# A change to a kernel

A Trainium2 kernel in Tile. Each change is traced through the code before it is run; then its result is given, and at the end why.

## The inputs

From the reference program:

~~~python
D_MODEL = 1024
BATCH = 1
SEQ = 1024
DEPTH = 1
ATT_HEADS = 4
ATT_QK_DIM = 64
ATT_V_DIM = 2 * ATT_QK_DIM
ATT_WIDTH = ATT_HEADS * ATT_V_DIM
Q_BLOCK = 128
NEG_LOGIT = -1e30
REL_BUCKETS = 32
REL_MAX_DIST = 128
LRU_WIDTH = 512
LRU_BLOCKS = 8
LRU_BLOCK_W = LRU_WIDTH // LRU_BLOCKS
LRU_CONV = 4
LRU_C = 8.0
SC_WIDTH = 512
SC_CONV = 3
CF_WIDTH = 512
CF_CONV = 31
N_BRANCH = 4
BRANCH_WIDTH = 512
FFN_HIDDEN = -(-8 * D_MODEL // (3 * 256)) * 256
PLE_DIM = 256
EPS = 1e-6
IN_WIDTHS = (ATT_WIDTH, ATT_WIDTH, ATT_WIDTH,
             LRU_WIDTH, LRU_WIDTH,
             SC_WIDTH, SC_WIDTH, SC_WIDTH,
             CF_WIDTH, CF_WIDTH,
             N_BRANCH * D_MODEL)
IN_TOTAL = sum(IN_WIDTHS)
kernel_name = "hybrid_parallel_gated_mixers"
_first_inputs = setup_inputs
_narrow_inputs = setup_inputs
~~~

The reference program's inputs, by name, type and shape:

~~~text
x: float32 [1, 1024, 1024]
p: float32 [1, 1, 1024, 256]
rel_bias: float32 [32, 4]
g_pre_mix: float32 [1, 1024]
w_in: float32 [1, 1024, 9216]
att_lambda: float32 [1, 4, 64]
att_subnorm_g: float32 [1, 128]
lru_conv_w: float32 [1, 4, 512]
lru_conv_b: float32 [1, 512]
lru_wa: float32 [1, 8, 64, 64]
lru_ba: float32 [1, 8, 64]
lru_wx: float32 [1, 8, 64, 64]
lru_bx: float32 [1, 8, 64]
lru_lambda: float32 [1, 512]
sc_conv_w: float32 [1, 3, 512]
cf_conv_w: float32 [1, 31, 512]
cf_conv_b: float32 [1, 512]
cf_ln_g: float32 [1, 512]
cf_ln_b: float32 [1, 512]
gate_b: float32 [1, 4, 1024]
w_branch: float32 [1, 4, 512, 1024]
w_o: float32 [1, 1024, 1024]
g_post_mix: float32 [1, 1024]
g_pre_ffn: float32 [1, 1024]
w_ffn_in: float32 [1, 1024, 5632]
w_ffn_out: float32 [1, 2816, 1024]
g_post_ffn: float32 [1, 1024]
w_ple_in: float32 [1, 256, 1024]
g_ple: float32 [1, 1024]
w_ple_gate: float32 [1, 1024, 1024]
~~~

## The kernel

This version passes the check below. Parts that the changes do not touch are left out, as marked.

~~~python
import math
from contextlib import ExitStack
import numpy as np
import concourse.bass as bass
import concourse.tile as tile
from concourse import mybir
from concourse.masks import make_identity
from concourse._compat import with_exitstack
F32 = mybir.dt.float32
F32R = mybir.dt.float32r
AF = mybir.ActivationFunctionType
ALU = mybir.AluOpType
AX = mybir.AxisListType.X
P = 128
S = 1024
D = 1024
NK = D // P
NT = S // P
HF = 512
HEADS = 4
BW = 512
NB = BW // P
HID = 2816
CF_K = 31
LAG = 2
NF = HID // P
EPS = 1e-6
LAM_INIT = 0.8 - 0.6 * math.exp(0.0)
C_Q, C_K, C_V, C_LX, C_LG, C_SB, C_SC, C_SX, C_CA, C_CG, C_GATE = [512 * i for i in range(11)]
MASKED = -8e30
U_BUFS, T_BUFS, T2_BUFS, RAW_BUFS, W_BUFS = 38, 6, 8, 2, 2
@with_exitstack
def tile_hybrid_layer(ctx: ExitStack, tc: tile.TileContext, a):
    nc = tc.nc
    x = a["x"][0]
    w_in = a["w_in"][0]
    w_br = a["w_branch"][0]
    cpool = ctx.enter_context(tc.tile_pool(name="cpool", bufs=1))
    up = ctx.enter_context(tc.tile_pool(name="up", bufs=U_BUFS))
    tp = ctx.enter_context(tc.tile_pool(name="tp", bufs=T_BUFS))
    t2 = ctx.enter_context(tc.tile_pool(name="t2", bufs=T2_BUFS))
    wp = ctx.enter_context(tc.tile_pool(name="wp", bufs=W_BUFS))
    gp = ctx.enter_context(tc.tile_pool(name="gp", bufs=2))
    sp = ctx.enter_context(tc.tile_pool(name="sp", bufs=4))
    dram = ctx.enter_context(tc.tile_pool(name="dram", bufs=1, space=bass.MemoryType.DRAM))
    serial = [0]
    def nm(s):
        serial[0] += 1
        return f"{s}_{serial[0]}"
    def utile(shape, dt, s):
        return up.tile(shape, dt, tag="u", name=nm(s))
    def ttile(n, s):
        return tp.tile([P, n], F32, tag="t", name=nm(s))
    def t2tile(s, dt=F32, shape=None):
        return t2.tile(shape or [P, HF], dt, tag="t2", name=nm(s))
    def stile(n, s):
        return sp.tile([P, n], F32, tag=f"s{n}", name=nm(s))
    def split(dst_hi, dst_lo, src):
        nc.scalar.activation(dst_hi, src, AF.Copy)
        nc.vector.tensor_sub(dst_lo, src, dst_hi.bitcast(F32))
    ident = cpool.tile([P, P], F32, name="ident")
    make_identity(nc, ident)
    eps_t = cpool.tile([P, 1], F32, name="eps_t")
    nc.vector.memset(eps_t, EPS)
    warm = cpool.tile([P, 1], F32, name="warm")
    nc.scalar.activation(warm, eps_t, AF.Sqrt)
    def bcast(ap, n, s):
        g = utile([P, n], F32, s)
        nc.scalar.dma_start(g, ap.broadcast_to([P, n]))
        return g
    def rms_scale(ss, n):
        r = stile(1, "rms")
        nc.scalar.activation(r, ss, AF.Sqrt, scale=1.0 / n, bias=eps_t)
        o = stile(1, "rstd")
        nc.vector.reciprocal(o, r)
        return o
    def sumsq(src, junk):
        ss = stile(1, "ss")
        nc.scalar.activation(junk, src, AF.Square, accum_out=ss)
        return ss
    class HalfT:
        def __init__(self, s):
            self.hi = [[utile([P, 2, HF], F32R, s + "h") for _ in range(4)] for _ in range(2)]
            self.lo = [[utile([P, 2, HF], F32R, s + "l") for _ in range(4)] for _ in range(2)]
        def part(self, tab, k, c0, n):
            h = c0 // HF
            return tab[h][k // 2][:, k % 2, c0 - h * HF:c0 - h * HF + n]
        def his(self, k, c0, n):
            return self.part(self.hi, k, c0, n)
        def los(self, k, c0, n):
            return self.part(self.lo, k, c0, n)
    def transpose_in(pool, tag, src, dst, t):
        h, c0 = t // 4, (t % 4) * P
        for b in range(2):
            ps = pool.tile([P, HF], F32, tag=tag, name=nm("tr"))
            for j in range(4):
                k = 4 * b + j
                nc.tensor.transpose(ps[:, j * P:(j + 1) * P], src[:, k * P:(k + 1) * P], ident)
            v = ps.rearrange("p (g j c) -> p g j c", g=2, j=2)
            for g in range(2):
                hi = dst.hi[h][2 * b + g][:, :, c0:c0 + P]
                lo = dst.lo[h][2 * b + g][:, :, c0:c0 + P]
                split(hi, lo, v[:, g])
    def load_w(src, nk=NK):
        raw = wp.tile([P, NK, P], F32, tag="raw", name=nm("raw"), bufs=RAW_BUFS)
        nc.sync.dma_start(raw[:, :nk, :], src.rearrange("(k p) c -> p k c", p=P))
        hi = wp.tile([P, NK, P], F32R, tag="whi", name=nm("whi"))
        lo = wp.tile([P, NK, P], F32R, tag="wlo", name=nm("wlo"))
        split(hi[:, :nk, :], lo[:, :nk, :], raw[:, :nk, :])
        return hi, lo
    def load_row(src, shape):
        raw = wp.tile(shape, F32, tag="raw", name=nm("raw"), bufs=RAW_BUFS)
        nc.sync.dma_start(raw, src)
        hi = utile(shape, F32R, "rwh")
        lo = utile(shape, F32R, "rwl")
        split(hi, lo, raw)
        return hi, lo
    def mm3(ps, triples, start=True, stop=True):
        n = len(triples)
        for i, (lh, ll, rh, rl) in enumerate(triples):
            nc.tensor.matmul(ps, lhsT=lh, rhs=rh, start=start and i == 0, stop=False)
            nc.tensor.matmul(ps, lhsT=lh, rhs=rl, start=False, stop=False)
            nc.tensor.matmul(ps, lhsT=ll, rhs=rh, start=False, stop=stop and i == n - 1)
    def run(steps):
        for f in steps:
            f()
    psA = ExitStack()
    pmm = psA.enter_context(tc.tile_pool(name="pmmA", bufs=2, space=bass.MemoryType.PSUM))
    pta = psA.enter_context(tc.tile_pool(name="ptaA", bufs=2, space=bass.MemoryType.PSUM))
    psc = psA.enter_context(tc.tile_pool(name="pscA", bufs=2, space=bass.MemoryType.PSUM))
    ed = dram.tile([S, D], F32, name="ed")
    def embed():
        steps = []
        def group(ts, cs):
            pe = pmm.tile([P, HF], F32, tag="mm", name=nm("pe"))
            mm3(pe, [(pT[k][0][:, ts], pT[k][1][:, ts], wpi[k][0][:, cs], wpi[k][1][:, cs]) for k in range(2)])
            e = t2tile("e")
            nc.scalar.activation(e, pe, AF.Copy)
            nc.scalar.dma_start(ed[ts, cs], e)
        wpi = [load_row(a["w_ple_in"][0][k * P:(k + 1) * P, :], [P, D]) for k in range(2)]
        pT = [(utile([P, S], F32R, "pTh"), utile([P, S], F32R, "pTl")) for _ in range(2)]
        for t in range(0, NT, 2):
            pt = t2tile("pt").rearrange("p (u c) -> p u c", u=2)
            nc.sync.dma_start(pt, a["p"][0, 0, t * P:(t + 2) * P, :].rearrange("(u p) c -> p u c", p=P))
            ps = psc.tile([P, HF], F32, tag="sc", name=nm("trp"))
            for k in range(2):
                for u in range(2):
                    nc.tensor.transpose(ps[:, (2 * k + u) * P:(2 * k + u + 1) * P], pt[:, u, k * P:(k + 1) * P], ident)
            for k in range(2):
                s = slice(t * P, (t + 2) * P)
                split(pT[k][0][:, s], pT[k][1][:, s], ps[:, 2 * k * P:(2 * k + 2) * P])
        for t in range(NT):
            ts = slice(t * P, (t + 1) * P)
            for c in range(2):
                cs = slice(c * HF, (c + 1) * HF)
                steps.append(lambda ts=ts, cs=cs: group(ts, cs))
        return steps
    v_hi, v_lo = {}, {}
    def load_v(b):
        c = C_V + b * 256
        return [load_row(w_in[q * 512:(q + 1) * 512, c:c + 256].rearrange("(k p) c -> p k c", p=P), [P, 4, 256])
                for q in range(2)]
    def proj_v(b, t, wv):
        if t % 4 == 0:
            v_hi[b, t // 4] = utile([P, 4, 256], F32R, "vh")
            v_lo[b, t // 4] = utile([P, 4, 256], F32R, "vl")
        ps = pmm.tile([P, HF], F32, tag="mm", name=nm("pv"))
        mm3(ps[:, 0:256], [(hT.his(k, t * P, P), hT.los(k, t * P, P), wv[k // 4][0][:, k % 4, :],
                            wv[k // 4][1][:, k % 4, :]) for k in range(NK)])
        split(v_hi[b, t // 4][:, t % 4, :], v_lo[b, t // 4][:, t % 4, :], ps[:, 0:256])
    def proj(col, evac):
        w = []
        ps = {}
        def step(h, part):
            if not w:
                w.extend(load_w(w_in[:, col:col + P]))
            hi, lo = w
            if part == 0:
                ps[h] = pmm.tile([P, HF], F32, tag="mm", name=nm("pz"))
            ks = range(part * 4, part * 4 + 4)
            mm3(ps[h], [(hi[:, k, :], lo[:, k, :], hT.his(k, h * HF, HF), hT.los(k, h * HF, HF)) for k in ks],
                part == 0, part == 1)
            if part == 1:
                evac(h, ps[h])
        return [lambda h=h, part=part: step(h, part) for h in range(2) for part in range(2)]
    def proj_qk(h):
        qs, kh, kl = [None] * 2, [None] * 2, [None]
        own = (slice(0, 64), slice(64, P))
        def evac_q(half, ps):
            s = slice(half * HF, (half + 1) * HF)
            for m in range(2):
                if half == 0:
                    qs[m] = utile([P, S], F32R, "qs")
                r, o = own[m], own[1 - m]
                nc.scalar.activation(qs[m][r, s], ps[r], AF.Copy)
                nc.vector.tensor_sub(qs[m][o, s], ps[r], qs[m][r, s].bitcast(F32))
        def evac_k(half, ps):
            s = slice(half * HF, (half + 1) * HF)
            for m in range(2):
                if half == 0:
                    kh[m] = utile([P, S], F32R, "kh")
                    if m == 1:
                        kl[0] = utile([P, S], F32R, "kl")
            for m in range(2):
                r, o = own[m], own[1 - m]
                nc.scalar.activation(kh[m][r, s], ps[r], AF.Copy)
                nc.scalar.activation(kh[m][o, s], ps[r], AF.Copy)
                nc.vector.tensor_sub(kl[0][r, s], ps[r], kh[m][r, s].bitcast(F32))
        return (qs, kh, kl), proj(C_Q + h * P, evac_q) + proj(C_K + h * P, evac_k)
    def attention(h, qk, fill):
        q_st, k_hi, k_lo = qk
        oall = utile([P, NT, P], F32, "oall")
        s1a = stile(8, "s1a")
        ssa = stile(8, "ssa")
        fill = list(fill)
        n_fill, n_done = len(fill), 0
        def scores(i):
            W = (i + 1) * P
            near = min(W, 256)
            qs = slice(i * P, (i + 1) * P)
            def score(ps, m, c0, c1):
                r = slice(m * 64, (m + 1) * 64)
                nc.tensor.matmul(ps, lhsT=q_st[m][:, qs], rhs=k_hi[m][:, c0:c1], start=True, stop=False)
                nc.tensor.matmul(ps, lhsT=q_st[m][r, qs], rhs=k_lo[0][r, c0:c1], start=False, stop=True)
            b8 = bias8[:, h, 256 - near:256]
            ss = stile(1, "sums")
            pm = []
            def soft(row, mx, m):
                p = ttile(S, "prob")
                nc.scalar.activation(p[:, :W], row, AF.Exp, bias=mx, scale=0.125,
                                     accum_out=s1a[:, i:i + 1] if m == 0 else ss)
                pm.append(p)
            if W <= HF:
                sc = psc.tile([P, 2, HF], F32, tag="sc", name=nm("sc"))
                for m in range(2):
                    score(sc[:, m, :W], m, 0, W)
                nv = sc[:, :, W - near:W]
                nc.vector.tensor_add(nv, nv, b8[:, None, :].broadcast_to([P, 2, near]))
                mx = stile(2, "mx")
                nc.vector.tensor_reduce(mx, sc[:, :, :W], axis=AX, op=ALU.max)
                nc.vector.tensor_scalar(mx, mx, -0.125, None, op0=ALU.mult)
                for m in range(2):
                    soft(sc[:, m, :W], mx[:, m:m + 1], m)
            else:
                for m in range(2):
                    sc = psc.tile([P, 2, HF], F32, tag="sc", name=nm("sc"))
                    score(sc[:, 0, S - W:HF], m, 0, W - HF)
                    score(sc[:, 1, :], m, W - HF, W)
                    row = sc.rearrange("p b c -> p (b c)")[:, S - W:S]
                    nc.vector.tensor_add(row[:, W - near:W], row[:, W - near:W], b8)
                    mx = stile(1, "mx")
                    nc.vector.tensor_reduce(mx, row, axis=AX, op=ALU.max)
                    nc.vector.tensor_scalar(mx, mx, -0.125, None, op0=ALU.mult)
                    soft(row, mx, m)
            rs = stile(1, "rs")
            nc.vector.reciprocal(rs, ss)
            ratio = stile(1, "ratio")
            nc.vector.tensor_scalar(ratio, rs, s1a[:, i:i + 1], neglam, op0=ALU.mult, op1=ALU.mult)
            nc.vector.scalar_tensor_tensor(pm[0][:, :W], in0=pm[1][:, :W], scalar=ratio, in1=pm[0][:, :W],
                                           op0=ALU.mult, op1=ALU.add)
            return pm[0]
        def turn(i, p):
            out = []
            for g0 in range(0, i + 1, 4):
                n = min(4, i + 1 - g0)
                ps = pta.tile([P, HF], F32, tag="ta", name=nm("ptr"))
                for j in range(n):
                    nc.tensor.transpose(ps[:, j * P:(j + 1) * P], p[:, (g0 + j) * P:(g0 + j + 1) * P], ident)
                th = t2tile("pth", F32R)
                tl = t2tile("ptl", F32R)
                split(th[:, :n * P], tl[:, :n * P], ps[:, :n * P])
                out += [(th[:, j * P:(j + 1) * P], tl[:, j * P:(j + 1) * P]) for j in range(n)]
            return out
        def weigh(i, pt):
            av = pta.tile([P, HF], F32, tag="ta", name=nm("av"))
            for kb, (ph, pl) in enumerate(pt):
                hc = slice((h % 2) * P, (h % 2 + 1) * P)
                vh = v_hi[h // 2, kb // 4][:, kb % 4, hc]
                vl = v_lo[h // 2, kb // 4][:, kb % 4, hc]
                nc.tensor.matmul(av[:, 0:P], lhsT=ph, rhs=vh, start=kb == 0, stop=False)
                nc.tensor.matmul(av[:, 0:P], lhsT=ph, rhs=vl, start=False, stop=False)
                nc.tensor.matmul(av[:, 0:P], lhsT=pl, rhs=vh, start=False, stop=kb == i)
            nc.vector.tensor_copy(oall[:, i, :], av[:, 0:P])
            junk = t2tile("junk")
            nc.scalar.activation(junk[:, 0:P], oall[:, i, :], AF.Square, accum_out=ssa[:, i:i + 1])
        prob = {0: scores(0)}
        for i in range(NT):
            if i + 1 < NT:
                prob[i + 1] = scores(i + 1)
            pt = turn(i, prob.pop(i))
            while n_done < n_fill * (i + 1) // NT:
                fill[n_done]()
                n_done += 1
            weigh(i, pt)
        r1 = stile(8, "r1")
        nc.vector.reciprocal(r1, s1a)
        f = stile(8, "f")
        nc.vector.tensor_mul(f, ssa, r1)
        nc.vector.tensor_mul(f, f, r1)
        nc.scalar.activation(f, f, AF.Sqrt, scale=1.0 / P, bias=eps_t)
        f2 = stile(8, "f2")
        nc.vector.reciprocal(f2, f)
        nc.vector.tensor_mul(f2, f2, r1)
        nc.vector.tensor_mul(oall, oall, f2[:, :, None].broadcast_to([P, NT, P]))
        y = utile([P, S], F32, "ya")
        for b in range(2):
            ps = pta.tile([P, HF], F32, tag="ta", name=nm("otr"))
            for j in range(4):
                nc.tensor.transpose(ps[:, j * P:(j + 1) * P], oall[:, 4 * b + j, :], ident)
            nc.scalar.activation(y[:, b * HF:(b + 1) * HF], ps, AF.Copy, scale=sub_g)
        return y
    merged = [None] * NK
    mT = []
    def gates(b, y, first=False, last=False, between=None):
        if last:
            mT.append(HalfT("mT"))
        for d in range(NK):
            gh, gl = load_w(w_in[:, C_GATE + b * D + d * P:C_GATE + b * D + (d + 1) * P])
            bh, bl = load_w(w_br[b][:, d * P:(d + 1) * P], NB)
            if first:
                merged[d] = utile([P, S], F32, "mrg")
            for h in range(2):
                s = slice(h * HF, (h + 1) * HF)
                pg = pmm.tile([P, HF], F32, tag="mm", name=nm("pg"))
                mm3(pg, [(gh[:, k, :], gl[:, k, :], hT.his(k, h * HF, HF), hT.los(k, h * HF, HF)) for k in range(NK)])
                g = gp.tile([P, HF], F32, tag="g", name=nm("gate"))
                nc.scalar.activation(g, pg, AF.Sigmoid, bias=gvec[:, b * NK + d:b * NK + d + 1])
                pb = pmm.tile([P, HF], F32, tag="mm", name=nm("pb"))
                mm3(pb, [(bh[:, k, :], bl[:, k, :], y[k][0][:, s], y[k][1][:, s]) for k in range(NB)])
                if first:
                    nc.vector.tensor_mul(merged[d][:, s], pb, g)
# ... lines 332 to 336 left out
                if between is not None:
                    between(2 * d + h)
    def conv(c, src, name, bias, j, K, t0, n, ops=None):
        def tap(k):
            sh = K - 1 - k
            a0 = max(t0, sh)
            if a0 >= t0 + n:
                return
            o = c[:, a0 - t0:n]
            nc.vector.scalar_tensor_tensor(o, in0=src[:, a0 - sh:t0 + n - sh], scalar=cv(name, j, k), in1=o,
                                           op0=ALU.mult, op1=ALU.add)
        def first():
            if bias is None:
                nc.vector.tensor_scalar(c, src[:, t0:t0 + n], cv(name, j, K - 1), None, op0=ALU.mult)
            else:
                nc.vector.tensor_scalar(c, src[:, t0:t0 + n], cv(name, j, K - 1), cv(bias, j),
                                        op0=ALU.mult, op1=ALU.add)
        return [first] + [lambda k=k: tap(k) for k in range(K - 1)]
    cf_u = []
    def cf_proj():
        def tile_steps(j):
            sg = []
            def evac_g(h, ps):
                if h == 0:
                    cf_u.append(utile([P, S], F32, "cfu"))
                g = t2tile("cfg")
                nc.scalar.activation(g, ps, AF.Sigmoid)
                sg.append(g)
            def evac_a(h, ps):
                nc.vector.tensor_mul(cf_u[j][:, h * HF:(h + 1) * HF], ps, sg[h])
            return proj(C_CG + j * P, evac_g) + proj(C_CA + j * P, evac_a)
        return sum([tile_steps(j) for j in range(NB)], [])
    def cf_conv():
        outs, steps = [], []
        for j in range(NB):
            c = utile([P, S], F32, "cfc")
            steps += conv(c, cf_u[j], "cf_conv_w", "cf_conv_b", j, CF_K, 0, S)
            outs.append(c)
        return outs, steps
    def cf_norm(c):
        y, rstd = [], []
        for h in range(2):
            s = slice(h * HF, (h + 1) * HF)
            mu = pta.tile([P, HF], F32, tag="ta", name=nm("mu"))
            for j in range(NB):
                nc.tensor.matmul(mu, lhsT=ones, rhs=c[j][:, s], start=j == 0, stop=j == NB - 1)
            var = pta.tile([P, HF], F32, tag="tr", name=nm("var"))
            for j in range(NB):
                nc.vector.tensor_sub(c[j][:, s], c[j][:, s], mu)
                sq = t2tile("sq")
                nc.scalar.activation(sq, c[j][:, s], AF.Square)
                nc.tensor.matmul(var, lhsT=ones, rhs=sq, start=j == 0, stop=j == NB - 1)
            sd = t2tile("sd")
            nc.scalar.activation(sd, var, AF.Sqrt, bias=eps_t)
            r = t2tile("rstd")
# ... lines 392 to 401 left out
    def lru():
# ... lines 403 to 409 left out
        for j in range(NB):
            zx = ttile(S, "lzx")
            def evac_x(h, ps):
                nc.scalar.activation(zx[:, h * HF:(h + 1) * HF], ps, AF.Copy)
            run(proj(C_LX + j * P, evac_x))
            gl = []
            def evac_g(h, ps):
                g = t2tile("lgelu")
                nc.scalar.activation(g, ps, AF.Gelu_apprx_tanh)
                gl.append(g)
# ... lines 420 to 422 left out
            for h in range(2):
# ... lines 424 to 426 left out
                pr = pta.tile([P, HF], F32, tag="ta", name=nm("pr"))
                nc.tensor.matmul(pr, lhsT=bds[:, 0, j, :], rhs=xc, start=True, stop=True)
                pi = pta.tile([P, HF], F32, tag="tr", name=nm("pi"))
# ... lines 430 to 447 left out
    def sconv(ys):
        def tile_steps(j):
            cx = ttile(S, "scx")
            y = utile([P, S], F32, "sy")
            ys.append(y)
            cs = []
            def evac_c(h, ps):
                c = t2tile("scc")
                nc.scalar.activation(c, ps, AF.Copy)
                cs.append(c)
            def evac_x(h, ps):
                nc.vector.tensor_mul(cx[:, h * HF:(h + 1) * HF], ps, cs[h])
            def evac_b(h, ps):
                c = t2tile("scv")
                run(conv(c, cx, "sc_conv_w", None, j, 3, h * HF, HF))
                nc.vector.tensor_mul(y[:, h * HF:(h + 1) * HF], ps, c)
            return proj(C_SC + j * P, evac_c) + proj(C_SX + j * P, evac_x) + proj(C_SB + j * P, evac_b)
        return [lambda j=j: tile_steps(j) for j in range(NB)]
    def split_all(ys):
        out = []
        for y in ys:
            hi, lo = utile([P, S], F32R, "ysh"), utile([P, S], F32R, "ysl")
            for h in range(2):
                s = slice(h * HF, (h + 1) * HF)
                split(hi[:, s], lo[:, s], y[:, s])
            out.append((hi, lo))
        return out
    def load_x(t):
        xt = utile([P, D], F32, "xt")
        nc.sync.dma_start(xt, x[t * P:(t + 1) * P, :])
        return xt
    tab = cpool.tile([P, 8], F32, name="tab")
    nc.scalar.dma_start(tab[0:32, 0:4], a["rel_bias"])
    nc.scalar.dma_start(tab[0:32, 4:8], a["rel_bias"][31:32, :].broadcast_to([32, 4]))
    hot = t2tile("hot")
    nc.scalar.dma_start(hot[0:32, 0:384], a["bucket_hot"])
    xts = [load_x(0)]
    g_bc = bcast(a["g_pre_mix"], D, "g_pre_mix")
    xts += [load_x(t) for t in range(1, 4)]
    hT = HalfT("hT")
    qk = {}
    qk[0], st = proj_qk(0)
    wv = None
    for t in range(NT):
        xt = xts[t]
        xn = ttile(D, "xn")
        r = rms_scale(sumsq(xt, xn), D)
        nc.vector.scalar_tensor_tensor(xn, in0=xt, scalar=r, in1=g_bc, op0=ALU.mult, op1=ALU.mult)
        transpose_in(pta, "ta", xn, hT, t)
        if t == 1:
            wv = load_v(0)
            xts += [load_x(u) for u in range(4, NT)]
        if t >= 1:
            proj_v(0, t - 1, wv)
        if t == 5:
            run(st[0:2] + st[4:6])
    proj_v(0, NT - 1, wv)
    run(st[2:4] + st[6:8])
    embed_steps = embed()
    tdf = stile(4, "tdf")
    nc.vector.tensor_sub(tdf[0:32], tab[0:32, 0:4], tab[0:32, 4:8])
    nc.vector.tensor_scalar(tdf[0:32], tdf[0:32], 8.0, None, op0=ALU.mult)
    trep = t2tile("trep").rearrange("p (h c) -> p h c", c=P)
    nc.vector.tensor_copy(trep[0:32], tdf[0:32, :, None].broadcast_to([32, HEADS, P]))
    bscr = dram.tile([P, HEADS, 384], F32, name="bscr")
    for g in range(2):
        rv = ttile(768, "rv").rearrange("p (h c) -> p h c", c=384)
        nc.vector.memset(rv[:, :, 256:384], MASKED)
        ps = psc.tile([P, 2, HF], F32, tag="sc", name=nm("pb"))
        for u in range(2):
            nc.tensor.matmul(ps[:, u, 0:384], lhsT=trep[0:32, 2 * g + u, :], rhs=hot[0:32, 0:384], start=True, stop=True)
        nc.vector.tensor_copy(rv[:, :, 0:256], ps[:, :, 0:256])
        nc.scalar.dma_start(bscr[:, 2 * g:2 * g + 2, :], rv)
    bias8 = utile([P, HEADS, 256], F32, "bias8")
    skew = bass.AP(tensor=bscr.tensor, offset=bscr.offset + 127, ap=[[HEADS * 384 - 1, P], [384, HEADS], [1, 256]])
    nc.scalar.dma_start(bias8, skew)
    vecs = [("lru_conv_w", 4), ("lru_conv_b", 1), ("lru_ba", 1), ("lru_bx", 1), ("lru_lambda", 1),
            ("sc_conv_w", 3), ("cf_conv_w", 31), ("cf_conv_b", 1), ("cf_ln_g", 1), ("cf_ln_b", 1)]
    rows = t2tile("rows")
    nc.vector.memset(rows, 0.0)
    pos, r0 = {}, 0
    for name, n in vecs:
        src = a[name]
        if name in ("lru_ba", "lru_bx"):
            src = src.rearrange("o b w -> o (b w)")
        elif n > 1:
            src = src[0]
        nc.scalar.dma_start(rows[r0:r0 + n, :], src)
        pos[name] = r0
        r0 += n
    NV = r0
    rows2 = t2tile("rows2")
    nc.vector.memset(rows2[:, :P], 0.0)
    nc.scalar.dma_start(rows2[0:32, 0:P], a["gate_b"][0].rearrange("b (d c) -> (b d) c", c=P))
    nc.scalar.dma_start(rows2[32:33, 0:P], a["att_subnorm_g"])
    cvec = cpool.tile([P, 4, NV], F32, name="cvec")
    ps = psc.tile([P, HF], F32, tag="sc", name=nm("tr"))
    for j in range(4):
        nc.tensor.transpose(ps[:, j * P:(j + 1) * P], rows[:, j * P:(j + 1) * P], ident)
    nc.vector.tensor_copy(cvec, ps.rearrange("p (j c) -> p j c", c=P)[:, :, 0:NV])
    gvec = cpool.tile([P, 33], F32, name="gvec")
    ps = psc.tile([P, HF], F32, tag="sc", name=nm("tr"))
    nc.tensor.transpose(ps[:, 0:P], rows2[:, 0:P], ident)
    nc.vector.tensor_copy(gvec, ps[:, 0:33])
    sub_g = cpool.tile([P, 1], F32, name="sub_g")
    nc.vector.tensor_scalar(sub_g, gvec[:, 32:33], 1.0 - LAM_INIT, None, op0=ALU.mult)
    def cv(name, j, k=0):
        return cvec[:, j, pos[name] + k:pos[name] + k + 1]
    lv = t2tile("lv")
    nc.scalar.dma_start(lv[:, 0:256], a["att_lambda"].rearrange("o f d -> o (f d)").broadcast_to([P, 256]))
    lq = t2tile("lq")
    lv4 = lv[:, 0:256].rearrange("p (f d) -> p f d", d=64)
    lq2 = lq[:, 0:128].rearrange("p (f d) -> p f d", d=64)
    nc.vector.tensor_mul(lq2, lv4[:, 0::2, :], lv4[:, 1::2, :])
    lsum = stile(2, "lsum")
    nc.vector.tensor_reduce(lsum, lq2, axis=AX, op=ALU.add)
    lexp = stile(2, "lexp")
    nc.scalar.activation(lexp, lsum, AF.Exp)
    neglam = cpool.tile([P, 1], F32, name="neglam")
    nc.vector.tensor_scalar(neglam, lexp[:, 1:2], lexp[:, 0:1], LAM_INIT, op0=ALU.subtract, op1=ALU.subtract)
    lam4 = cvec[:, :, pos["lru_lambda"]]
    z = stile(4, "z")
    nc.vector.tensor_scalar(z, lam4, -1.0, None, op0=ALU.mult)
    za = stile(4, "za")
    nc.vector.tensor_tensor(za, lam4, z, op=ALU.min)
    ez = stile(4, "ez")
    nc.scalar.activation(ez, za, AF.Exp)
    den = stile(4, "den")
    nc.vector.tensor_scalar(den, ez, 2.0, None, op0=ALU.add)
    q4 = stile(4, "q4")
    nc.vector.reciprocal(q4, den)
    at = cpool.tile([P, 4], F32, name="at")
    nc.vector.tensor_mul(at, ez, q4)
    at2 = cpool.tile([P, 4], F32, name="at2")
    nc.vector.tensor_mul(at2, at, at)
    ser = cpool.tile([P, 4], F32, name="ser")
    nc.vector.memset(ser, 1.0 / 19.0)
    for d in (17, 15, 13, 11, 9, 7, 5, 3, 1):
        nc.vector.tensor_mul(ser, ser, at2)
        nc.vector.tensor_scalar(ser, ser, 1.0 / d, None, op0=ALU.add)
    nc.vector.tensor_mul(ser, ser, at)
    zp = stile(4, "zp")
    nc.vector.tensor_scalar(zp, z, 0.0, 0.5, op0=ALU.max, op1=ALU.mult)
    nc.vector.tensor_add(ser, ser, zp)
    sp8 = cpool.tile([P, 4], F32, name="sp8")
    nc.vector.tensor_scalar(sp8, ser, 16.0, None, op0=ALU.mult)
    nsp8 = cpool.tile([P, 4], F32, name="nsp8")
    nc.vector.tensor_scalar(nsp8, ser, -16.0, None, op0=ALU.mult)
    ones = cpool.tile([P, P], F32, name="ones")
    nc.vector.memset(ones, 1.0 / BW)
    run(embed_steps)
    y_att = []
    qk[1], f = proj_qk(1)
    y_att.append(attention(0, qk[0], f))
    qk[2], f = proj_qk(2)
    y_att.append(attention(1, qk[1], f))
    qk[3], f = proj_qk(3)
    wv = load_v(1)
    run([lambda t=t: proj_v(1, t, wv) for t in range(NT)])
    y_att.append(attention(2, qk[2], f))
    y_att.append(attention(3, qk[3], cf_proj()))
    psA.close()
    psB = ExitStack()
    pmm = psB.enter_context(tc.tile_pool(name="pmmB", bufs=4, space=bass.MemoryType.PSUM))
    pta = psB.enter_context(tc.tile_pool(name="ptaB", bufs=2, space=bass.MemoryType.PSUM))
    cf, taps = cf_conv()
    def conv_some(n):
        run(taps[:n])
        del taps[:n]
    gates(0, split_all(y_att), first=True, between=lambda n: conv_some(5))
    y_sc = []
    steps = [st for f in sconv(y_sc)[:3] for st in f()]
    for st in steps:
        st()
        conv_some(2)
    conv_some(len(taps))
    y_cf = cf_norm(cf)
    run(sconv(y_sc)[3]())
    gates(3, y_cf)
    y_sc = split_all(y_sc)
# ... lines 628 to 633 left out
    x1d = dram.tile([S, D], F32, name="x1d")
    m = mT[0]
    h2T = HalfT("h2T")
    for t in range(NT):
        ts = slice(t * P, (t + 1) * P)
# ... lines 639 to 642 left out
        for c in range(2):
            cs = slice(c * HF, (c + 1) * HF)
            ps = pmm.tile([P, HF], F32, tag="mm", name=nm("po"))
            mm3(ps, [(m.his(k, t * P, P), m.los(k, t * P, P), wo[k][0][:, cs], wo[k][1][:, cs]) for k in range(NK)])
            junk = t2tile("junk")
# ... lines 648 to 654 left out
            o = t2tile("on")
# ... lines 656 to 666 left out
    def ffn_in(f):
# ... lines 668 to 671 left out
        for h in range(2):
            s = slice(h * HF, (h + 1) * HF)
            pg = pmm.tile([P, HF], F32, tag="mm", name=nm("fg"))
# ... lines 675 to 677 left out
            pu = pmm.tile([P, HF], F32, tag="mm", name=nm("fu"))
# ... lines 679 to 682 left out
    def ffn_out(ci, hid, wts):
        first, last = ci == 0, ci == len(chunks) - 1
        n = len(hid)
        for t in range(NT):
# ... lines 687 to 689 left out
            for c in range(2):
                cs = slice(c * HF, (c + 1) * HF)
                ps = pta.tile([P, HF], F32, tag="tr" if c == 1 and not last else "ta", name=nm("fo"))
# ... lines 693 to 705 left out
    def ffn_post(t):
        ts = slice(t * P, (t + 1) * P)
# ... lines 708 to 717 left out
        for b in range(2):
            ps = pta.tile([P, HF], F32, tag="tr", name=nm("tr3"))
# ... lines 720 to 726 left out
    def ple(t):
        ts = slice(t * P, (t + 1) * P)
# ... lines 729 to 731 left out
        for c in range(2):
            cs = slice(c * HF, (c + 1) * HF)
            pg = pmm.tile([P, HF], F32, tag="mm", name=nm("pgate"))
# ... lines 735 to 753 left out
_INS = ["x", "p", "rel_bias", "g_pre_mix", "w_in", "att_lambda", "att_subnorm_g", "lru_conv_w", "lru_conv_b",
# ... lines 755 to 757 left out
def bucket_hot():
    n = 255 - np.arange(384)
    nf = np.maximum(n, 1).astype(np.float32)
    large = 16 + (np.log(nf / np.float32(16)) / np.float32(math.log(8.0)) * np.float32(16)).astype(np.int32)
    b = np.where(n < 16, n, np.minimum(large, 31))
    return ((np.arange(32)[:, None] == b[None, :]) & (n >= 0)[None, :]).astype(np.float32)
def kernel(**inputs):
# ... lines 765 to 768 left out
    for name in _INS:
        arr = np.ascontiguousarray(inputs[name])
        arrays[f"in_{name}_dram"] = arr
        aps[name] = nc.dram_tensor(f"in_{name}_dram", arr.shape, mybir.dt.from_np(arr.dtype), kind="ExternalInput").ap()
    hot = bucket_hot()
    arrays["bucket_hot_dram"] = hot
    aps["bucket_hot"] = nc.dram_tensor("bucket_hot_dram", hot.shape, F32, kind="ExternalInput").ap()
    aps["out"] = nc.dram_tensor("out_0_dram", (1, S, D), F32, kind="ExternalOutput").ap()
# ... lines 777 to 781 left out
~~~

## The check

Each version is built for the chip and then run in the instruction-level simulator with its race detector on. The run must end, and the outputs must be finite and agree with the reference within bounds. A version can fail by a data race, a semaphore race, a deadlock, NaN or inf, wrong values, a read of memory that it has not written, or a refusal by the build. The simulator fills memory that was never written with NaN and refuses most reads of bytes that still belong to an earlier tile. Tile gives a tile its slot at its first write; tiles of one tag take their slots in the order in which the code first writes them, while other ready work may be reordered; a deadlock over slots is found when the kernel is built.

## Change 1, to the kernel above

~~~diff
--- before.py
+++ after.py
@@ -55,18 +55,18 @@
         return t2.tile(shape or [P, HF], dt, tag="t2", name=nm(s))
     def stile(n, s):
         return sp.tile([P, n], F32, tag=f"s{n}", name=nm(s))
-    def split(dst_hi, dst_lo, src):
+    def split(dst_hi, dst_lo, src, eng=None):
         nc.scalar.activation(dst_hi, src, AF.Copy)
-        nc.vector.tensor_sub(dst_lo, src, dst_hi.bitcast(F32))
+        (eng or nc.vector).tensor_sub(dst_lo, src, dst_hi.bitcast(F32))
     ident = cpool.tile([P, P], F32, name="ident")
     make_identity(nc, ident)
-    eps_t = cpool.tile([P, 1], F32, name="eps_t")
+    misc = cpool.tile([P, 16], F32, name="misc")
+    eps_t, warm, sub_g, neglam, sp8, nsp8 = [misc[:, i:j] for i, j in ((0, 1), (1, 2), (2, 3), (3, 4), (4, 8), (8, 12))]
     nc.vector.memset(eps_t, EPS)
-    warm = cpool.tile([P, 1], F32, name="warm")
     nc.scalar.activation(warm, eps_t, AF.Sqrt)
-    def bcast(ap, n, s):
+    def bcast(ap, n, s, eng=None):
         g = utile([P, n], F32, s)
-        nc.scalar.dma_start(g, ap.broadcast_to([P, n]))
+        (eng or nc.scalar).dma_start(g, ap.broadcast_to([P, n]))
         return g
     def rms_scale(ss, n):
         r = stile(1, "rms")
@@ -101,12 +101,19 @@
                 hi = dst.hi[h][2 * b + g][:, :, c0:c0 + P]
                 lo = dst.lo[h][2 * b + g][:, :, c0:c0 + P]
                 split(hi, lo, v[:, g])
-    def load_w(src, nk=NK):
+    def load_w(src, nk=NK, eng=None):
         raw = wp.tile([P, NK, P], F32, tag="raw", name=nm("raw"), bufs=RAW_BUFS)
         nc.sync.dma_start(raw[:, :nk, :], src.rearrange("(k p) c -> p k c", p=P))
         hi = wp.tile([P, NK, P], F32R, tag="whi", name=nm("whi"))
         lo = wp.tile([P, NK, P], F32R, tag="wlo", name=nm("wlo"))
-        split(hi[:, :nk, :], lo[:, :nk, :], raw[:, :nk, :])
+        split(hi[:, :nk, :], lo[:, :nk, :], raw[:, :nk, :], eng)
+        return hi, lo
+    def load_row_w(src, shape, eng=None):
+        raw = wp.tile(shape, F32, tag="raw", name=nm("raw"), bufs=RAW_BUFS)
+        nc.sync.dma_start(raw, src)
+        hi = wp.tile(shape, F32R, tag="whi", name=nm("whi"))
+        lo = wp.tile(shape, F32R, tag="wlo", name=nm("wlo"))
+        split(hi, lo, raw, eng)
         return hi, lo
     def load_row(src, shape):
         raw = wp.tile(shape, F32, tag="raw", name=nm("raw"), bufs=RAW_BUFS)
@@ -130,35 +137,39 @@
     psc = psA.enter_context(tc.tile_pool(name="pscA", bufs=2, space=bass.MemoryType.PSUM))
     ed = dram.tile([S, D], F32, name="ed")
     def embed():
-        steps = []
-        def group(ts, cs):
+        w, pT = [], {}
+        def turn(h):
+            if not w:
+                w.extend(load_row_w(a["w_ple_in"][0][k * P:(k + 1) * P, :], [P, D], nc.gpsimd) for k in range(2))
+            hi, lo = utile([P, 2, HF], F32R, "pTh"), utile([P, 2, HF], F32R, "pTl")
+            for t in range(2):
+                pt = t2tile("pt").rearrange("p (u c) -> p u c", u=2)
+                r0 = h * HF + t * 256
+                nc.sync.dma_start(pt, a["p"][0, 0, r0:r0 + 256, :].rearrange("(u p) c -> p u c", p=P))
+                ps = pmm.tile([P, HF], F32, tag="mm", name=nm("trp"))
+                for k in range(2):
+                    for u in range(2):
+                        nc.tensor.transpose(ps[:, (2 * k + u) * P:(2 * k + u + 1) * P], pt[:, u, k * P:(k + 1) * P], ident)
+                split(hi[:, :, t * 256:(t + 1) * 256], lo[:, :, t * 256:(t + 1) * 256],
+                      ps.rearrange("p (k c) -> p k c", k=2))
+            pT[h] = hi, lo
+        def group(t, c):
+            hi, lo = pT[t // 4]
+            ts, cs = slice((t % 4) * P, (t % 4 + 1) * P), slice(c * HF, (c + 1) * HF)
             pe = pmm.tile([P, HF], F32, tag="mm", name=nm("pe"))
-            mm3(pe, [(pT[k][0][:, ts], pT[k][1][:, ts], wpi[k][0][:, cs], wpi[k][1][:, cs]) for k in range(2)])
+            mm3(pe, [(hi[:, k, ts], lo[:, k, ts], w[k][0][:, cs], w[k][1][:, cs]) for k in range(2)])
             e = t2tile("e")
             nc.scalar.activation(e, pe, AF.Copy)
-            nc.scalar.dma_start(ed[ts, cs], e)
-        wpi = [load_row(a["w_ple_in"][0][k * P:(k + 1) * P, :], [P, D]) for k in range(2)]
-        pT = [(utile([P, S], F32R, "pTh"), utile([P, S], F32R, "pTl")) for _ in range(2)]
-        for t in range(0, NT, 2):
-            pt = t2tile("pt").rearrange("p (u c) -> p u c", u=2)
-            nc.sync.dma_start(pt, a["p"][0, 0, t * P:(t + 2) * P, :].rearrange("(u p) c -> p u c", p=P))
-            ps = psc.tile([P, HF], F32, tag="sc", name=nm("trp"))
-            for k in range(2):
-                for u in range(2):
-                    nc.tensor.transpose(ps[:, (2 * k + u) * P:(2 * k + u + 1) * P], pt[:, u, k * P:(k + 1) * P], ident)
-            for k in range(2):
-                s = slice(t * P, (t + 2) * P)
-                split(pT[k][0][:, s], pT[k][1][:, s], ps[:, 2 * k * P:(2 * k + 2) * P])
-        for t in range(NT):
-            ts = slice(t * P, (t + 1) * P)
-            for c in range(2):
-                cs = slice(c * HF, (c + 1) * HF)
-                steps.append(lambda ts=ts, cs=cs: group(ts, cs))
+            nc.scalar.dma_start(ed[t * P:(t + 1) * P, cs], e)
+        steps = []
+        for h in range(2):
+            steps.append(lambda h=h: turn(h))
+            steps += [lambda t=t, c=c: group(t, c) for t in range(4 * h, 4 * h + 4) for c in range(2)]
         return steps
     v_hi, v_lo = {}, {}
-    def load_v(b):
+    def load_v(b, eng=None):
         c = C_V + b * 256
-        return [load_row(w_in[q * 512:(q + 1) * 512, c:c + 256].rearrange("(k p) c -> p k c", p=P), [P, 4, 256])
+        return [load_row_w(w_in[q * 512:(q + 1) * 512, c:c + 256].rearrange("(k p) c -> p k c", p=P), [P, 4, 256], eng)
                 for q in range(2)]
     def proj_v(b, t, wv):
         if t % 4 == 0:
@@ -168,12 +179,12 @@
         mm3(ps[:, 0:256], [(hT.his(k, t * P, P), hT.los(k, t * P, P), wv[k // 4][0][:, k % 4, :],
                             wv[k // 4][1][:, k % 4, :]) for k in range(NK)])
         split(v_hi[b, t // 4][:, t % 4, :], v_lo[b, t // 4][:, t % 4, :], ps[:, 0:256])
-    def proj(col, evac):
+    def proj(col, evac, eng=None):
         w = []
         ps = {}
         def step(h, part):
             if not w:
-                w.extend(load_w(w_in[:, col:col + P]))
+                w.extend(load_w(w_in[:, col:col + P], eng=eng))
             hi, lo = w
             if part == 0:
                 ps[h] = pmm.tile([P, HF], F32, tag="mm", name=nm("pz"))
@@ -183,7 +194,7 @@
             if part == 1:
                 evac(h, ps[h])
         return [lambda h=h, part=part: step(h, part) for h in range(2) for part in range(2)]
-    def proj_qk(h):
+    def proj_qk(h, eng=None):
         qs, kh, kl = [None] * 2, [None] * 2, [None]
         own = (slice(0, 64), slice(64, P))
         def evac_q(half, ps):
@@ -206,14 +217,12 @@
                 nc.scalar.activation(kh[m][r, s], ps[r], AF.Copy)
                 nc.scalar.activation(kh[m][o, s], ps[r], AF.Copy)
                 nc.vector.tensor_sub(kl[0][r, s], ps[r], kh[m][r, s].bitcast(F32))
-        return (qs, kh, kl), proj(C_Q + h * P, evac_q) + proj(C_K + h * P, evac_k)
-    def attention(h, qk, fill):
+        return (qs, kh, kl), proj(C_Q + h * P, evac_q, eng) + proj(C_K + h * P, evac_k, eng)
+    def head(h, qk):
         q_st, k_hi, k_lo = qk
-        oall = utile([P, NT, P], F32, "oall")
-        s1a = stile(8, "s1a")
-        ssa = stile(8, "ssa")
-        fill = list(fill)
-        n_fill, n_done = len(fill), 0
+        state = {}
+        s1a = cpool.tile([P, NT], F32, name=f"s1a_{h}")
+        ssa = cpool.tile([P, NT], F32, name=f"ssa_{h}")
         def scores(i):
             W = (i + 1) * P
             near = min(W, 256)
@@ -280,34 +289,52 @@
                 nc.tensor.matmul(av[:, 0:P], lhsT=ph, rhs=vh, start=kb == 0, stop=False)
                 nc.tensor.matmul(av[:, 0:P], lhsT=ph, rhs=vl, start=False, stop=False)
                 nc.tensor.matmul(av[:, 0:P], lhsT=pl, rhs=vh, start=False, stop=kb == i)
-            nc.vector.tensor_copy(oall[:, i, :], av[:, 0:P])
+            if i == 0:
+                state["o"] = utile([P, NT, P], F32, "oall")
+            oall = state["o"]
+            nc.scalar.activation(oall[:, i, :], av[:, 0:P], AF.Copy)
             junk = t2tile("junk")
-            nc.scalar.activation(junk[:, 0:P], oall[:, i, :], AF.Square, accum_out=ssa[:, i:i + 1])
+            nc.scalar.activation(junk[:, 0:P], av[:, 0:P], AF.Square, accum_out=ssa[:, i:i + 1])
+        def finish():
+            oall = state["o"]
+            r1 = stile(8, "r1")
+            nc.vector.reciprocal(r1, s1a)
+            f = stile(8, "f")
+            nc.vector.tensor_mul(f, ssa, r1)
+            nc.vector.tensor_mul(f, f, r1)
+            nc.scalar.activation(f, f, AF.Sqrt, scale=1.0 / P, bias=eps_t)
+            f2 = stile(8, "f2")
+            nc.vector.reciprocal(f2, f)
+            nc.vector.tensor_mul(f2, f2, r1)
+            nc.vector.tensor_mul(oall, oall, f2[:, :, None].broadcast_to([P, NT, P]))
+            y = utile([P, S], F32, "ya")
+            for b in range(2):
+                ps = pta.tile([P, HF], F32, tag="ta", name=nm("otr"))
+                for j in range(4):
+                    nc.tensor.transpose(ps[:, j * P:(j + 1) * P], oall[:, 4 * b + j, :], ident)
+                nc.scalar.activation(y[:, b * HF:(b + 1) * HF], ps, AF.Copy, scale=sub_g)
+            return y
+        return scores, turn, weigh, finish
+    def attention(qk, fills):
+        heads, y, ended = {}, [], 0
+        def scores(n):
+            h, i = divmod(n, NT)
+            if i == 0:
+                heads[h] = head(h, qk[h])
+            return heads[h][0](i)
         prob = {0: scores(0)}
-        for i in range(NT):
-            if i + 1 < NT:
-                prob[i + 1] = scores(i + 1)
-            pt = turn(i, prob.pop(i))
-            while n_done < n_fill * (i + 1) // NT:
-                fill[n_done]()
-                n_done += 1
-            weigh(i, pt)
-        r1 = stile(8, "r1")
-        nc.vector.reciprocal(r1, s1a)
-        f = stile(8, "f")
-        nc.vector.tensor_mul(f, ssa, r1)
-        nc.vector.tensor_mul(f, f, r1)
-        nc.scalar.activation(f, f, AF.Sqrt, scale=1.0 / P, bias=eps_t)
-        f2 = stile(8, "f2")
-        nc.vector.reciprocal(f2, f)
-        nc.vector.tensor_mul(f2, f2, r1)
-        nc.vector.tensor_mul(oall, oall, f2[:, :, None].broadcast_to([P, NT, P]))
-        y = utile([P, S], F32, "ya")
-        for b in range(2):
-            ps = pta.tile([P, HF], F32, tag="ta", name=nm("otr"))
-            for j in range(4):
-                nc.tensor.transpose(ps[:, j * P:(j + 1) * P], oall[:, 4 * b + j, :], ident)
-            nc.scalar.activation(y[:, b * HF:(b + 1) * HF], ps, AF.Copy, scale=sub_g)
+        for n in range(HEADS * NT):
+            h, i = divmod(n, NT)
+            done, todo = fills[h]
+            if n + 1 < HEADS * NT:
+                prob[n + 1] = scores(n + 1)
+            pt = heads[h][1](i, prob.pop(n))
+            if i < done:
+                run(todo[len(todo) * i // done:len(todo) * (i + 1) // done])
+            heads[h][2](i, pt)
+            if i == 1 and h > 0:
+                y.append(heads[h - 1][3]())
+        y.append(heads[HEADS - 1][3]())
         return y
     merged = [None] * NK
     mT = []
@@ -364,7 +391,7 @@
                 sg.append(g)
             def evac_a(h, ps):
                 nc.vector.tensor_mul(cf_u[j][:, h * HF:(h + 1) * HF], ps, sg[h])
-            return proj(C_CG + j * P, evac_g) + proj(C_CA + j * P, evac_a)
+            return proj(C_CG + j * P, evac_g, nc.gpsimd) + proj(C_CA + j * P, evac_a, nc.gpsimd)
         return sum([tile_steps(j) for j in range(NB)], [])
     def cf_conv():
         outs, steps = [], []
@@ -476,13 +503,13 @@
         xt = utile([P, D], F32, "xt")
         nc.sync.dma_start(xt, x[t * P:(t + 1) * P, :])
         return xt
+    xts = [load_x(0)]
+    g_bc = bcast(a["g_pre_mix"], D, "g_pre_mix", nc.sync)
     tab = cpool.tile([P, 8], F32, name="tab")
     nc.scalar.dma_start(tab[0:32, 0:4], a["rel_bias"])
     nc.scalar.dma_start(tab[0:32, 4:8], a["rel_bias"][31:32, :].broadcast_to([32, 4]))
     hot = t2tile("hot")
     nc.scalar.dma_start(hot[0:32, 0:384], a["bucket_hot"])
-    xts = [load_x(0)]
-    g_bc = bcast(a["g_pre_mix"], D, "g_pre_mix")
     xts += [load_x(t) for t in range(1, 4)]
     hT = HalfT("hT")
     qk = {}
@@ -503,7 +530,6 @@
             run(st[0:2] + st[4:6])
     proj_v(0, NT - 1, wv)
     run(st[2:4] + st[6:8])
-    embed_steps = embed()
     tdf = stile(4, "tdf")
     nc.vector.tensor_sub(tdf[0:32], tab[0:32, 0:4], tab[0:32, 4:8])
     nc.vector.tensor_scalar(tdf[0:32], tdf[0:32], 8.0, None, op0=ALU.mult)
@@ -549,7 +575,6 @@
     ps = psc.tile([P, HF], F32, tag="sc", name=nm("tr"))
     nc.tensor.transpose(ps[:, 0:P], rows2[:, 0:P], ident)
     nc.vector.tensor_copy(gvec, ps[:, 0:33])
-    sub_g = cpool.tile([P, 1], F32, name="sub_g")
     nc.vector.tensor_scalar(sub_g, gvec[:, 32:33], 1.0 - LAM_INIT, None, op0=ALU.mult)
     def cv(name, j, k=0):
         return cvec[:, j, pos[name] + k:pos[name] + k + 1]
@@ -563,7 +588,6 @@
     nc.vector.tensor_reduce(lsum, lq2, axis=AX, op=ALU.add)
     lexp = stile(2, "lexp")
     nc.scalar.activation(lexp, lsum, AF.Exp)
-    neglam = cpool.tile([P, 1], F32, name="neglam")
     nc.vector.tensor_scalar(neglam, lexp[:, 1:2], lexp[:, 0:1], LAM_INIT, op0=ALU.subtract, op1=ALU.subtract)
     lam4 = cvec[:, :, pos["lru_lambda"]]
     z = stile(4, "z")
@@ -589,23 +613,25 @@
     zp = stile(4, "zp")
     nc.vector.tensor_scalar(zp, z, 0.0, 0.5, op0=ALU.max, op1=ALU.mult)
     nc.vector.tensor_add(ser, ser, zp)
-    sp8 = cpool.tile([P, 4], F32, name="sp8")
     nc.vector.tensor_scalar(sp8, ser, 16.0, None, op0=ALU.mult)
-    nsp8 = cpool.tile([P, 4], F32, name="nsp8")
     nc.vector.tensor_scalar(nsp8, ser, -16.0, None, op0=ALU.mult)
     ones = cpool.tile([P, P], F32, name="ones")
     nc.vector.memset(ones, 1.0 / BW)
-    run(embed_steps)
-    y_att = []
-    qk[1], f = proj_qk(1)
-    y_att.append(attention(0, qk[0], f))
-    qk[2], f = proj_qk(2)
-    y_att.append(attention(1, qk[1], f))
-    qk[3], f = proj_qk(3)
-    wv = load_v(1)
-    run([lambda t=t: proj_v(1, t, wv) for t in range(NT)])
-    y_att.append(attention(2, qk[2], f))
-    y_att.append(attention(3, qk[3], cf_proj()))
+    fills = []
+    for h in range(1, HEADS):
+        qk[h], f = proj_qk(h, nc.gpsimd)
+        fills.append([7, f])
+    cfp = cf_proj()
+    fills.append([8, cfp[8:]])
+    wv1 = []
+    def step_v(t):
+        if t == 0:
+            wv1.extend(load_v(1, nc.gpsimd))
+        proj_v(1, t, wv1)
+    fills[0][1] += embed()
+    fills[1][1] += [lambda t=t: step_v(t) for t in range(NT)]
+    fills[2][1] += cfp[:8]
+    y_att = attention(qk, fills)
     psA.close()
     psB = ExitStack()
     pmm = psB.enter_context(tc.tile_pool(name="pmmB", bufs=4, space=bass.MemoryType.PSUM))
~~~

### Trace

1. The diff in order.
- `split` gains `eng` for the subtraction.
- `eps_t`, `warm`, `sub_g`, `neglam`, `sp8`, `nsp8` become columns of one `misc` tile [P, 16].
- `bcast` gains an engine for its DMA.
- `load_w` gains `eng`. A new `load_row_w` uses tags `raw`, `whi`, `wlo` of `wp` where `load_row` used tag `u`.
- `embed` becomes lazy steps, with its weights from `load_row_w` and its transposes in `pmm` tag `mm`.
- `load_v` now calls `load_row_w`, so V weights leave tag `u` for `whi`/`wlo`.
- `proj`, `proj_qk` and `cf_proj` pass `eng` on.
- `attention` is split into `head` (scores, turn, weigh, finish) and one loop over 32 blocks. `s1a`/`ssa` move to `cpool`, and `oall` is created at `i == 0`.
- Startup DMA order changes, and `embed_steps` leaves the prologue.
- The main sequence becomes `fills` and one `attention(qk, fills)`.

2. GpSimd operands. `eng` reaches `split` only from `load_w` and `load_row_w`, where `src` is `raw` and the destinations are `whi`/`wlo`, all SBUF. The Trainium skill's GPSIMD reference forbids PSUM to that engine; no PSUM operand reaches it here. The splits in `transpose_in`, `turn` and `proj_v` pass no `eng` and stay on Vector.

3. `misc`. Columns: 0 by memset, 1 by the warm Sqrt, 2 by the `sub_g` tensor_scalar, 3 by `neglam`, 4:8 and 8:12 by the two final multiplies. Columns 12:16 belong to no name. `sub_g` and `neglam` are written before `attention` is called; `eps_t` is written before the warm activation reads it. No unwritten column is read by a printed line.

4. `load_row_w` shapes. [P, 1024] and [P, 4, 256] in fp32 are 4096 bytes per partition, the same as [P, 8, 128]. Each tag keeps its slot size. The count of slots is `W_BUFS` = 2 for `whi` and `wlo`, and `RAW_BUFS` = 2.

5. Does any user hold `whi` for long while another needs it? In the old text V weights sat in tag `u`, so only `load_w` used `whi`. Run the prologue loop by hand.
- t = 0: no V work; `whi` is empty. `st` from `proj_qk(0)` is only closures, so no load has happened.
- t = 1: `wv = load_v(0)` makes `whi` #1 (q = 0) and #2 (q = 1), likewise `wlo` #1 and #2. Both slots of each tag are filled. Then `proj_v(0, 0, wv)`.
- t = 2, 3, 4: `proj_v(0, 1..3, wv)` read all four tiles, since `k // 4` runs over 0 and 1.
- t = 5: `proj_v(0, 4, wv)`, then `run(st[0:2] + st[4:6])`. `st[0]` is Q's `step(0, 0)`: `w` is empty, so `load_w` makes `whi` #3 and `wlo` #3. `st[4]` does the same for K with #4.
- t = 6, 7: `proj_v(0, 5, wv)` and `proj_v(0, 6, wv)`, then after the loop `proj_v(0, NT - 1, wv)`.

So `whi` #3 needs the slot of #1 or #2, and both are still read by `proj_v(0, 5)`, `(0, 6)` and `(0, 7)`, which the code writes later.

6. Can the scheduler get round this by running those three V blocks first? Other ready work may be reordered, so it is worth testing. `raw` #3 can be filled, since `raw` #1 and #2 are released after their splits. The Scalar copy into `whi` #3 cannot start without a slot. The V blocks need `wv`, the transposed `hT` columns, and a PSUM tile: `ps = pmm.tile([P, HF], F32, tag="mm", name=nm("pv"))`.

Tag `mm` has 2 slots, and its tiles are first written in code order. That order around t = 5 is: `pv` of block 4, `pz` of Q half 0, `pz` of K half 0, `pv` of block 5, 6, 7. `pz` of Q is first written by `mm3(ps[h], [(hi[:, k, :], ...` with `hi` = `whi` #3. So `pv` of block 5 may not be first written before `pz` of Q.

The circle: `whi` #3 waits for the release of `whi` #1 or #2; that release waits for `proj_v(0, 7)`; `pv` of block 7 waits its turn behind `pz` of Q; `pz` of Q waits for `whi` #3. No free third slot of `whi` or `wlo` exists to break it, and which slot is chosen makes no difference. A cycle over slots is found when the kernel is built.

7. Is the same shape present later? In `fills[0]` the eight Q/K steps of head 1 precede `embed`. `turn(0)` then takes both `whi` slots, and 16 `group` steps read them with no `load_w` in between; `fills[1]` starts later. In `fills[1]`, `step_v(0)` takes both slots after the Q/K steps of head 2, and eight `proj_v` steps read them before `fills[2]` begins. Those uses are contiguous, so no `whi` demand falls inside them.

8. Filling order in `attention`. `fills[0]` has 8 + 18 = 26 steps over `done` = 7. At i = 0 it runs steps 0 to 2, at i = 3 steps 11 to 13, at i = 6 steps 22 to 25. `scores(8)` of head 1 is issued at n = 7, after all of them, so `qk[1]` is complete. `v_hi[1, ...]` is complete after i = 6 of head 1, before head 2's first `weigh`. `ed` is written by the embed groups, ahead of phase B.

9. `t2` while `cfg` tiles are held. `fills[2]` has 16 steps over 7: `evac_g` falls at steps 9 (i = 4) and 11 (i = 5), `evac_a` at 13 and 15 (i = 6). Two `cfg` tiles stay live while `turn(6)` takes four, six of the eight slots, and slots come from a free pool. This closes.

10. `head`/`finish`. `s1a` and `ssa` get all eight columns before `finish`, which runs at i = 1 of the next head or after the loop. `weigh` now reads `av` twice on Scalar, in order after the matmuls. PSUM is still 2 + 2 + 4 = 8 banks. The left-out lines do not bear on step 6.

11. Weighing. The one fault found is the prologue's V weights, now in the two-slot `whi`/`wlo` tags, held across `run(st[0:2] + st[4:6])`. It depends on no timing: slot counts and tag order fix it. The forecast is a deadlock over slots, reported by the build before any value is computed.

Verdict before the run: it deadlocks (chance of passing: 4 in 100).

### Result

The version deadlocked.

~~~text
DeadlockException: Deadlock detected!
Tile raw_146_859 (needed by I-860, InstDMACopy from kernel.py::106) is waiting for a slot of tag 'raw' of pool 'wp' (bufs=2); all of that tag's slots are held by raw_78_442, raw_84_479.
Tile whi_79_444 (needed by I-446, InstActivation from kernel.py::59) is waiting for a slot of tag 'whi' of pool 'wp' (bufs=2); all of that tag's slots are held by whi_36_181, whi_39_187.
If the tiles on a line above must be live at the same time, raise bufs= for their tag or give some of them another tag.
  line 803, in kernel: with tile.TileContext(nc) as tc:
~~~

## Why change 1 failed

Another version passed the same check. Against the failing version:

~~~diff
--- before.py
+++ after.py
@@ -115,12 +115,12 @@
         lo = wp.tile(shape, F32R, tag="wlo", name=nm("wlo"))
         split(hi, lo, raw, eng)
         return hi, lo
-    def load_row(src, shape):
+    def load_row(src, shape, eng=None):
         raw = wp.tile(shape, F32, tag="raw", name=nm("raw"), bufs=RAW_BUFS)
         nc.sync.dma_start(raw, src)
         hi = utile(shape, F32R, "rwh")
         lo = utile(shape, F32R, "rwl")
-        split(hi, lo, raw)
+        split(hi, lo, raw, eng)
         return hi, lo
     def mm3(ps, triples, start=True, stop=True):
         n = len(triples)
@@ -167,9 +167,9 @@
             steps += [lambda t=t, c=c: group(t, c) for t in range(4 * h, 4 * h + 4) for c in range(2)]
         return steps
     v_hi, v_lo = {}, {}
-    def load_v(b, eng=None):
+    def load_v(b, load, eng=None):
         c = C_V + b * 256
-        return [load_row_w(w_in[q * 512:(q + 1) * 512, c:c + 256].rearrange("(k p) c -> p k c", p=P), [P, 4, 256], eng)
+        return [load(w_in[q * 512:(q + 1) * 512, c:c + 256].rearrange("(k p) c -> p k c", p=P), [P, 4, 256], eng)
                 for q in range(2)]
     def proj_v(b, t, wv):
         if t % 4 == 0:
@@ -522,7 +522,7 @@
         nc.vector.scalar_tensor_tensor(xn, in0=xt, scalar=r, in1=g_bc, op0=ALU.mult, op1=ALU.mult)
         transpose_in(pta, "ta", xn, hT, t)
         if t == 1:
-            wv = load_v(0)
+            wv = load_v(0, load_row)
             xts += [load_x(u) for u in range(4, NT)]
         if t >= 1:
             proj_v(0, t - 1, wv)
@@ -626,7 +626,7 @@
     wv1 = []
     def step_v(t):
         if t == 0:
-            wv1.extend(load_v(1, nc.gpsimd))
+            wv1.extend(load_v(1, load_row_w, nc.gpsimd))
         proj_v(1, t, wv1)
     fills[0][1] += embed()
     fills[1][1] += [lambda t=t: step_v(t) for t in range(NT)]
~~~

In the prologue, `wv = load_v(0)` now goes through `load_row_w`, whose two calls fill both slots of `whi` (`wp` has `W_BUFS` = 2): the message's `whi_36_181` and `whi_39_187`. `proj_v` reads them up to `proj_v(0, NT - 1, wv)`. At t = 5, `run(st[0:2] + st[4:6])` calls `load_w`, so `whi_79_444`, written by the `split` activation I-446, needs a slot.

The blocks 5 to 7 that would free one come later in code, and their `pv` tiles share `pmm` tag `mm` with Q's `pz`. A tag's first writes keep code order, so they cannot go ahead of a `pz` that needs `whi_79_444`.

The `raw` line is a consequence: `raw_78_442` and `raw_84_479` are held because their splits cannot finish, so `raw_146_859`, a later `load_w`, waits.

The deciding rule, slots per tag with first writes in code order, comes from the check's statement; the message confirms the holders. That `mm` closes the loop is likely, since the message names only `raw` and `whi`.

The repair passes `load_row` to `load_v(0, load_row)`, putting these weights in tag `u` again, as in the original passing kernel, and gives `load_row` an `eng` argument. It cures the cycle. `load_v(1, load_row_w, nc.gpsimd)` stays in `whi`/`wlo`.

On a chip. The build stops while the instructions are being ordered, so no program exists and nothing reaches a chip.

The trace in hindsight. The forecast was right. Step 5 decided it, by running the prologue by hand: V weights fill both `whi` slots at t = 1, Q's `load_w` asks for a third at t = 5, and blocks 5 to 7 still read them. Step 6 closed the cycle through tag `mm`. The message names those `whi` holders. The trace did not mention the `raw` wait, which follows from the `whi` one. The passing version keeps `embed` and `load_v(1, ...)` on `load_row_w`, so step 7's view that those uses are contiguous agrees with a build that finishes; steps 8 to 10 are likewise consistent with that pass. Step 10 set the left-out lines aside, and the verdict did not rest on them.

To carry over. When a change moves weights from a large pool tag into a two-slot tag used by other loads, list every load of that tag coded between the first and last read of those weights, and check whether the reads that would free a slot can be ordered before that load.
